# A change to a kernel

A Trainium2 kernel in Tile for eight cores. Each change is traced through the code before it is run; then its result is given, and at the end why.

## The inputs

From the reference program:

~~~python
D_MODEL = 2048
BATCH = 1
SEQ = 256
DEPTH = 1
CHUNK = 64
Q_BLOCK = 128
FOX_HEADS = 8
FOX_HEAD_DIM = 128
FOX_WIDTH = FOX_HEADS * FOX_HEAD_DIM
HG_HEADS = 8
HG_KEY_DIM = 128
HG_VAL_DIM = 128
HG_KW = HG_HEADS * HG_KEY_DIM
HG_VW = HG_HEADS * HG_VAL_DIM
PEER_HEADS = 8
PEER_NKEYS = 128
PEER_EXPERTS = PEER_NKEYS * PEER_NKEYS
PEER_DKEY = 256
PEER_HALF = PEER_DKEY // 2
PEER_TOPK = 16
PEER_TOK_BLOCK = 128
EPS = 1e-6
SPLIT_SIZES = (FOX_WIDTH, FOX_WIDTH, FOX_WIDTH, FOX_HEADS,
               HG_KW, HG_KW, HG_VW, HG_VW,
               D_MODEL, D_MODEL)
N_IN = sum(SPLIT_SIZES)
kernel_name = "fox_hgrn2_peer_gated_hybrid"
_drawn_inputs = setup_float32
def setup_float32(seed: int = 0) -> dict:
    key = jax.random.key(0)
    ks = jax.random.split(key, 16)
    f32 = jnp.float32
    nrm = lambda k, shape, s: (jax.random.normal(k, shape, f32) * s)
    return {
        "x": nrm(ks[0], (BATCH, SEQ, D_MODEL), 1.0),
        "norm1_g": 1.0 + nrm(ks[1], (DEPTH, D_MODEL), 0.02),
        "w_in": nrm(ks[2], (DEPTH, D_MODEL, N_IN), D_MODEL ** -0.5),
        "fox_f_bias": 2.0 + nrm(ks[3], (DEPTH, FOX_HEADS), 0.1),
        "hg_lb_logits": nrm(ks[4], (DEPTH + 1, HG_KW), 0.1),
        "hg_norm_g": 1.0 + nrm(ks[5], (DEPTH, HG_VW), 0.02),
        "w_a_up": nrm(ks[6], (DEPTH, FOX_WIDTH, D_MODEL), FOX_WIDTH ** -0.5),
        "w_b_up": nrm(ks[7], (DEPTH, HG_VW, D_MODEL), HG_VW ** -0.5),
        "w_o": nrm(ks[8], (DEPTH, D_MODEL, D_MODEL), D_MODEL ** -0.5),
        "norm2_g": 1.0 + nrm(ks[9], (DEPTH, D_MODEL), 0.02),
        "peer_wq": nrm(ks[10], (DEPTH, D_MODEL, PEER_HEADS * PEER_DKEY), D_MODEL ** -0.5),
        "peer_keys": nrm(ks[11], (DEPTH, PEER_HEADS, 2, PEER_NKEYS, PEER_HALF), PEER_HALF ** -0.5),
        "peer_u": nrm(ks[12], (DEPTH, PEER_EXPERTS, D_MODEL), D_MODEL ** -0.5),
        "peer_v": nrm(ks[13], (DEPTH, PEER_EXPERTS, D_MODEL), (PEER_HEADS * PEER_TOPK) ** -0.5),
        "norm_f_g": 1.0 + nrm(ks[14], (D_MODEL,), 0.02),
    }
def setup_float32(seed=0):
    import zlib
    import numpy as np
    out = dict(_drawn_inputs(seed))
    spreads = {}
    factors = {'norm1_g': 4.518,
     'fox_f_bias': 3.882,
     'hg_lb_logits': 8.0,
     'hg_norm_g': 21.357,
     'norm2_g': 64.0,
     'norm_f_g': 7.763}
    for name, (base, spread) in spreads.items():
        noise = np.random.default_rng([zlib.crc32(name.encode()), seed]).standard_normal(out[name].shape)
        drawn = base * np.exp(spread * noise) if base else spread * noise
        out[name] = __import__('jax').numpy.asarray(drawn.astype(out[name].dtype))
    for name, factor in factors.items():
        out[name] = (out[name] * factor).astype(out[name].dtype)
    return out
def setup_inputs():
    return {k: jnp.asarray(v).astype(jnp.bfloat16) for k, v in setup_float32(0).items()}
~~~

## The kernel

This version passes the check below.

~~~python
from contextlib import ExitStack
import numpy as np
import ml_dtypes
import concourse.bass as bass
import concourse.tile as tile
from concourse import mybir
BF = mybir.dt.bfloat16
F32 = mybir.dt.float32
U8 = mybir.dt.uint8
U32 = mybir.dt.uint32
ALU = mybir.AluOpType
AF = mybir.ActivationFunctionType
AX = mybir.AxisListType
RG = [list(range(8))]
EPS = 1e-6
NEG = -1.0e30
S4, S8 = 24, 7
ALL = ("core_a", "core_b", "hbm")
def input_shard_spec():
    return {
        "hg_lb_logits": (None, ALL),
        "hg_norm_g": (None, ALL),
        "fox_f_bias": (None, ALL),
        "w_a_up": (None, None, ALL),
        "w_b_up": (None, None, ALL),
        "w_o": (None, None, ALL),
        "norm2_g": (None, ALL),
        "peer_wq": (None, None, ALL),
        "peer_keys": (None, ALL, None, None, None),
        "peer_u": (None, ALL, None),
        "peer_v": (None, ALL, None),
    }
def _tables():
    idx = np.arange(128)
    ident = np.eye(128)
    sel = np.zeros((128, 64))
    sel[idx, idx % 16] = 1
    sel[idx, 32 + 16 + idx % 16] = 1
    cm = np.where(idx[None] <= idx[:, None], 0.0, NEG)
    tri = (idx[:, None] <= idx[None]).astype(np.float32)
    cb = np.concatenate([ident, np.tile(idx[None], (128, 1)), cm, tri, sel], axis=1).astype(ml_dtypes.bfloat16)
    s, t = idx[:, None], idx[None]
    ms = []
    for h in (64, 32, 16, 8):
        same = s // (2 * h) == t // (2 * h)
        ms.append(same & (s % (2 * h) < h) & (t % (2 * h) >= h))
    ms.append((s // 8 == t // 8) & (s <= t))
    cu = np.concatenate(ms, axis=1).astype(np.uint8)
    return cb, cu
def kernel(tc, ins, outs):
    E = mybir.EngineType
    with tc.manual_schedule(engines={E.PE, E.Activation, E.DVE, E.SP, E.Pool}):
        _body(tc, ins, outs)
def _body(tc, ins, outs):
    nc = tc.nc
    cb_np, cu_np = _tables()
    cb_d = nc.inline_tensor(cb_np, name="tab_cb")
    cu_d = nc.inline_tensor(cu_np, name="tab_cu")
    V, S, G, T = nc.vector, nc.scalar, nc.gpsimd, nc.tensor
    class Exchange:
        def __init__(self, dests):
            self.cm = tc.collective(replica_groups=RG, shared_outs=[d for d in dests], sems=len(dests))
            self.cc = self.cm.__enter__()
            self.n = 0
        def send(self, o, i, kind, pat, sizes=None):
            sem = self.cc.sems[self.n]
            self.n += 1
            inc = self.cc.remote_dma_broadcast_einops(o, i, remote_sem=sem, sizes=sizes, **{kind: pat})
            return sem, inc, o
        def wait(self, h):
            self.cc.wait_inc(h[0], h[1], acquire=[h[2]])
        def close(self):
            self.cm.__exit__(None, None, None)
    with ExitStack() as top:
        const = top.enter_context(tc.sbuf_pool(name="const", bufs=1))
        psum = top.enter_context(tc.psum_pool(name="psum", bufs=1))
        long = top.enter_context(tc.sbuf_pool(name="long", bufs=1))
        big = top.enter_context(tc.sbuf_pool(name="big", bufs=1))
        nbig = [0]
        def slot(shape, dt=BF, tag="s4", bufs=S4):
            nbig[0] += 1
            return big.tile(shape, dt, name=f"{tag}_{nbig[0]}", tag=tag, bufs=bufs)
        def s8(shape, dt=BF):
            return slot(shape, dt, "s8", S8)
        nps = [0]
        def ps(shape, dt=F32, tag="ps", bufs=6):
            nps[0] += 1
            return psum.tile(shape, dt, name=f"ps{nps[0]}", tag=tag, bufs=bufs)
        epa = ExitStack()
        pa = epa.enter_context(tc.sbuf_pool(name="pa", bufs=1, side="right"))
        cb = const.tile([128, 576], BF, name="cb")
        cu = pa.tile([128, 5, 128], U8, name="cu")
        ident, iota, cmask = (cb[:, i * 128 : i * 128 + 128] for i in range(3))
        sel = [cb[:, 512:544], cb[:, 544:576]]
        loads = []
        def ld(out, in_, win=0, after=None):
            h = nc.sync.dma_start(out=out, in_=in_)
            for name in ([loads[-win]] if win else []) + ([after.ins.name] if after is not None else []):
                tc.add_manual_dep(
                    h.ins, name,
                    mybir.DependencyInfo(mybir.DependencyClass.Sync, mybir.DependencyReason.DATA),
                    reason="bounds the loads in flight",
                )
            loads.append(h.ins.name)
        xn = s8([128, 2, 2048])
        x0 = ins["x"][0]
        ld(cb[:], cb_d[:, :])
        ld(xn[:, 0, :], x0[0:128, :])
        g1n = pa.tile([16, 128], BF, name="g1n")
        S.dma_start(out=g1n[:], in_=ins["norm1_g"][0].rearrange("(k p) -> k p", p=128))
        ld(xn[:, 1, :], x0[128:256, :])
        lbl = pa.tile([128, 2], BF, name="lbl")
        S.dma_start(out=lbl[:], in_=ins["hg_lb_logits"][:, :].rearrange("l k -> k l"))
        fb = pa.tile([128, 1], BF, name="fb")
        S.dma_start(out=fb[:], in_=ins["fox_f_bias"][:, :].to_broadcast([128, 1]))
        pid = nc.sync.partition_id()
        w0 = ins["w_in"][0].rearrange("(k p) n -> p k n", p=128)
        W = {}
        def wload(name, off, stride, n, win=0):
            t = slot([128, 16, n]) if n == 128 else s8([128, 16, n])
            for h in range(1 if n < 256 else 2):
                ks = slice(0, 16) if n < 256 else slice(h * 8, h * 8 + 8)
                ld(t[:, ks, :], w0[:, ks, bass.ds(pid * stride + off, n)], win=win)
            W[name] = t
        wload("hf", 3080 + 1024, 128, 128)
        wload("hq", 3080, 128, 128)
        wload("ga", 7176, 256, 256)
        wfv = pa.tile([128, 16, 129], BF, name="w_fv")
        ld(wfv[:, :, 0:128], w0[:, :, bass.ds(pid * 128 + 2048, 128)])
        ld(wfv[:, :, 128:129], w0[:, :, bass.ds(pid + 3072, 1)])
        wload("fq", 0, 128, 128)
        wload("fk", 1024, 128, 128)
        ld(cu[:].rearrange("p a b -> p (a b)"), cu_d[:, :])
        wload("hi", 3080 + 2048, 128, 128)
        gbc = pa.tile([128, 128], BF, name="gbc")
        ld(gbc[:], ins["hg_norm_g"][:, :].to_broadcast([128, 128]))
        wload("hg", 3080 + 3072, 128, 128)
        wload("gb", 9224, 256, 256, 2)
        wa = slot([128, 8, 256])
        ld(wa[:], ins["w_a_up"][0].rearrange("(k p) n -> p k n", p=128), win=2)
        wb = slot([128, 8, 256])
        ld(wb[:], ins["w_b_up"][0].rearrange("(k p) n -> p k n", p=128), win=2)
        u0 = ins["peer_u"][0]
        v0 = ins["peer_v"][0]
        UN = {}
        PT = (1, 2, 3)
        def uload(i, after=None):
            UN[i] = slot([128, 2048])
            u = u0[i * 128 : i * 128 + 128, :]
            if i not in PT:
                uv = u.rearrange("(m j) (a f) -> a j m f", m=4, a=4)
                for a in range(4):
                    ld(
                        UN[i][a * 32 : a * 32 + 32, :].rearrange("p (m f) -> p m f", m=4), uv[a],
                        win=0 if after is not None else 8, after=after if a == 0 else None,
                    )
            else:
                ld(UN[i][:], u, win=5 if i == 1 else 2, after=after)
        UT = {}
        def uhalf(i, g, act):
            if g == 0:
                UT[i] = slot([128, 16, 128])
            tp = ps([128, 8, 128], BF, tag="tr", bufs=2)
            un = UN[i][:].rearrange("p (q k) -> p k q", k=16)
            for k in range(8):
                T.transpose(tp[:, k, :], un[:, g * 8 + k], ident)
            if act:
                S.copy(UT[i][:, g * 8 : g * 8 + 8, :], tp[:])
            else:
                V.tensor_copy(UT[i][:, g * 8 : g * 8 + 8, :], tp[:])
        def ublocks(i):
            UT[i] = slot([128, 8, 128, 2])
            V.transpose(
                UT[i][:].rearrange("p k j s -> p (k j s)").bitcast(U32).rearrange("p (k m j) -> p m k j", k=8, m=4),
                UN[i][:].bitcast(U32).rearrange("p (m q k) -> p m k q", m=4, k=8),
            )
        def ut(i, k):
            return UT[i][:, k, :] if i in PT else UT[i][:, k // 2, :, k % 2]
        xo = long.tile([128, 2, 256], BF, name="xo")
        g2 = long.tile([128, 2], BF, name="g2")
        kn = long.tile([128, 2, 128], BF, name="kn")
        oaA = slot([128, 8, 256])
        obA = slot([128, 8, 256])
        mgA = [slot([128, 8, 256]) for _ in range(2)]
        hiA = [slot([128, 8, 256]) for _ in range(2)]
        ssA = long.tile([8, 256], F32, name="ssA")
        x1A = long.tile([128, 8, 64], BF, name="x1A")
        X1 = Exchange([oaA[:], obA[:], mgA[0][:], mgA[1][:], hiA[0][:], hiA[1][:], ssA[:], x1A[:]])
        neghalf = const.tile([128, 2], F32, name="neghalf")
        G.memset(neghalf[:], -0.5)
        onesf = const.tile([128, 128], F32, name="onesf")
        G.memset(onesf[:], 1.0)
        ones = const.tile([128, 1], BF, name="ones")
        G.memset(ones[:], 1.0)
        one_t = pa.tile([128, 256], F32, name="one_t")
        G.memset(one_t[:], 1.0)
        AT = pa.tile([128, 3, 128], BF, name="AT")
        G.memset(AT[:], 0.0)
        identf = const.tile([128, 128], F32, name="identf")
        G.tensor_copy(identf[:], ident)
        trif = pa.tile([128, 128], F32, name="trif")
        G.tensor_copy(trif[:], cb[:, 384:512])
        ident2 = const.tile([128, 128], BF, name="ident2")
        iota8 = const.tile([128, 128, 8], BF, name="iota8")
        S.preload_act_table_set("sigmoid_and_others")
        junk = slot([128, 2048])
        ss1 = pa.tile([128, 2], F32, name="ss1")
        for tt in range(2):
            S.activation(junk[:], xn[:, tt, :], AF.Square, accum_out=ss1[:, tt : tt + 1])
        g1p = ps([128, 16], BF)
        g1T = pa.tile([128, 16], F32, name="g1T")
        hT = s8([128, 16, 256])
        ms1 = pa.tile([128, 2], F32, name="ms1")
        rstd = pa.tile([128, 2], F32, name="rstd")
        for tt in range(2):
            for g in range(2):
                xp = ps([128, 8, 128], BF)
                for kk in range(8):
                    k = g * 8 + kk
                    T.transpose(xp[:, kk, :], xn[:, tt, k * 128 : k * 128 + 128], ident)
                if tt + g == 0:
                    T.transpose(g1p[:], g1n[:], ident[:16, :16])
                    V.tensor_copy(g1T[:], g1p[:])
                if tt + g == 2:
                    V.tensor_scalar(ms1[:], ss1[:], 1.0 / 2048, EPS, ALU.mult, ALU.add)
                V.tensor_tensor(
                    hT[:, g * 8 : g * 8 + 8, tt * 128 : tt * 128 + 128],
                    xp[:],
                    g1T[:, g * 8 : g * 8 + 8].unsqueeze(2).to_broadcast([128, 8, 128]),
                    ALU.mult,
                )
        G.tensor_tensor(rstd[:], ms1[:], neghalf[:], ALU.pow)
        lbd = pa.tile([128, 1], F32, name="lbd")
        V.tensor_tensor(lbd[:], lbl[:, 0:1], lbl[:, 1:2], ALU.subtract)
        lb = pa.tile([128, 1], F32, name="lb")
        S.activation(lb[:], lbd[:], AF.Sigmoid)
        oml = pa.tile([128, 1], F32, name="oml")
        V.tensor_scalar(oml[:], lb[:], -1.0, 1.0, ALU.mult, ALU.add)
        noml = pa.tile([128, 1], F32, name="noml")
        V.tensor_scalar(noml[:], lb[:], 1.0, None, ALU.subtract)
        fbf = pa.tile([128, 1], F32, name="fbf")
        V.tensor_copy(fbf[:], fb[:])
        def z_cols(w, c0=0):
            p = ps([128, 256])
            for k in range(16):
                T.matmul(p[:], lhsT=w[:, k, c0 : c0 + 128], rhs=hT[:, k, :], start=k == 0, stop=k == 15)
            return p
        def z_rows(w, n):
            p = ps([128, 2, n])
            for tt in range(2):
                for k in range(16):
                    T.matmul(
                        p[:, tt, :], lhsT=hT[:, k, tt * 128 : tt * 128 + 128], rhs=w[:, k, :n],
                        start=k == 0, stop=k == 15,
                    )
            return p
        phf = ps([128, 256])
        rstdh = pa.tile([128, 2], F32, name="rstdh")
        dg = pa.tile([128, 2, 128], F32, name="dg")
        rbp = ps([128, 256])
        for k in range(16):
            T.matmul(phf[:], lhsT=W["hf"][:, k, :], rhs=hT[:, k, :], start=k == 0, stop=k == 15)
            if k == 11:
                for tt in range(2):
                    G.tensor_scalar(dg[:, tt, :], identf[:], rstd[:, tt : tt + 1], None, ALU.mult)
                    T.matmul(
                        rbp[:, tt * 128 : tt * 128 + 128], lhsT=onesf[:], rhs=dg[:, tt, :], start=True, stop=True
                    )
        rbc = pa.tile([128, 256], F32, name="rbc")
        V.tensor_copy(rbc[:], rbp[:])
        zhf = pa.tile([128, 256], F32, name="zhf")
        V.tensor_tensor(zhf[:], phf[:], rbc[:], ALU.mult)
        sgf = pa.tile([128, 256], F32, name="sgf")
        S.activation(sgf[:], zhf[:], AF.Sigmoid)
        V.tensor_scalar(rstdh[:], rstd[:], 0.5, None, ALU.mult)
        G.tensor_scalar(ident2[:], ident, 2.0, None, ALU.mult)
        fg = pa.tile([128, 256], F32, name="fg")
        V.tensor_scalar(fg[:], sgf[:], oml[:], lb[:], ALU.mult, ALU.add)
        kin = pa.tile([128, 256], F32, name="kin")
        V.tensor_scalar(kin[:], sgf[:], noml[:], oml[:], ALU.mult, ALU.add)
        p = z_cols(W["hq"])
        zhq = pa.tile([128, 256], F32, name="zhq")
        V.tensor_tensor(zhq[:], p[:], rbc[:], ALU.mult)
        sgq = pa.tile([128, 256], F32, name="sgq")
        S.activation(sgq[:], zhq[:], AF.Sigmoid)
        S.preload_act_table_set("natural_log_exp_and_others")
        logf = pa.tile([128, 256], F32, name="logf")
        S.activation(logf[:], fg[:], AF.Ln)
        b = pa.tile([128, 256], F32, name="b")
        V.tensor_tensor_scan(b[:], one_t[:], logf[:], 0.0, ALU.mult, ALU.add)
        th = {}
        def gate_z(nme, ct):
            if nme not in th:
                th[nme] = (
                    slot([128, 2, 256], F32, "s2", 4),
                    slot([128, 2, 256], F32, "s2", 4),
                )
            p = z_cols(W[nme], ct * 128)
            V.tensor_tensor(th[nme][0][:, ct, :], p[:], rbc[:], ALU.mult)
        def gate_t(nme, ct):
            z, t = th[nme]
            S.activation(t[:, ct, :], z[:, ct, :], AF.Tanh, scale=0.5)
        gate_z("ga", 0)
        gate_z("ga", 1)
        pfv = z_rows(wfv, 129)
        zf = pa.tile([128, 2], F32, name="zf")
        V.tensor_tensor(zf[:], pfv[:, :, 128], rstd[:], ALU.mult)
        V.tensor_scalar(zf[:], zf[:], fbf[:], None, ALU.add)
        az = pa.tile([128, 2], F32, name="az")
        S.activation(az[:], zf[:], AF.Abs)
        S.activation(az[:], az[:], AF.Exp, scale=-1.0)
        S.activation(az[:], az[:], AF.Ln, bias=1.0)
        zneg = pa.tile([128, 2], F32, name="zneg")
        V.tensor_scalar(zneg[:], zf[:], -1.0, 0.0, ALU.mult, ALU.max)
        qin = pa.tile([128, 256], F32, name="qin")
        G.tensor_tensor(qin[:], zhq[:], sgq[:], ALU.mult)
        G.tensor_copy(iota8[:], iota.unsqueeze(2).to_broadcast([128, 128, 8]))
        fv = pa.tile([128, 2, 128], BF, name="fv")
        for tt in range(2):
            S.activation(fv[:, tt, :], pfv[:, tt, 0:128], AF.Copy, scale=rstd[:, tt : tt + 1])
        nlf = pa.tile([128, 2], F32, name="nlf")
        nlb = pa.tile([128, 2, 128], F32, name="nlb")
        LV = (128, 64, 32, 16, 8)
        DE = s8([128, 7, 256], F32)
        EE = s8([128, 7, 256], F32)
        XX = slot([128, 7, 256])
        def blk(ap, h):
            return ap.rearrange("p (n s h) -> p n s h", s=2, h=h)
        b8 = b[:].rearrange("p (n h) -> p n h", h=8)
        mid8 = b8[:, :, 3:4].to_broadcast([128, 32, 8])
        for li, h in enumerate(LV):
            bb = blk(b[:], h)
            dd = blk(DE[:, li, :], h)
            nb = 128 // h
            mid = bb[:, :, 0, h - 1 : h].to_broadcast([128, nb, h])
            V.tensor_tensor(dd[:, :, 1, :], bb[:, :, 1, :], mid, ALU.subtract)
            V.tensor_tensor(dd[:, :, 0, :], mid, bb[:, :, 0, :], ALU.subtract)
            if li == 0:
                V.tensor_tensor(nlf[:], zneg[:], az[:], ALU.add)
                for tt in range(2):
                    G.tensor_scalar(nlb[:, tt, :], onesf[:], nlf[:, tt : tt + 1], None, ALU.mult)
            if li in (1, 3):
                S.activation(EE[:, li - 1 : li + 1, :], DE[:, li - 1 : li + 1, :], AF.Exp)
        S.activation(EE[:, 4, :], DE[:, 4, :], AF.Exp)
        G.tensor_tensor(DE[:, 5, :].rearrange("p (n h) -> p n h", h=8), b8, mid8, ALU.subtract)
        G.tensor_tensor(DE[:, 6, :].rearrange("p (n h) -> p n h", h=8), mid8, b8, ALU.subtract)
        V.tensor_scalar(DE[:, 5:7, :], DE[:, 5:7, :], 80.0, None, ALU.min)
        S.activation(EE[:, 5:7, :], DE[:, 5:7, :], AF.Exp)
        S.preload_act_table_set("exp_and_others")
        p = z_cols(W["fq"])
        qT = pa.tile([128, 256], BF, name="qT")
        V.tensor_tensor(qT[:], p[:], rbc[:], ALU.mult)
        p = z_cols(W["fk"])
        for li, h in enumerate(LV):
            ee, xx = blk(EE[:, li, :], h), blk(XX[:, li, :], h)
            V.tensor_tensor(xx[:, :, 1, :], ee[:, :, 1, :], blk(qin[:], h)[:, :, 1, :], ALU.mult)
            V.tensor_tensor(xx[:, :, 0, :], ee[:, :, 0, :], blk(kin[:], h)[:, :, 0, :], ALU.mult)
        G.tensor_tensor(XX[:, 5, :], EE[:, 5, :], qin[:], ALU.mult)
        G.tensor_tensor(XX[:, 6, :], EE[:, 6, :], kin[:], ALU.mult)
        kT = pa.tile([128, 256], BF, name="kT")
        V.scalar_tensor_tensor(kT[:], p[:], 128.0**-0.5, rbc[:], ALU.mult, ALU.mult)
        SP = ps([128, 384])
        T.matmul(SP[:, 0:128], lhsT=ident, rhs=cmask, start=True, stop=False)
        T.matmul(SP[:, 256:384], lhsT=ident, rhs=cmask, start=False, stop=False)
        for o in (0, 128):
            T.matmul(SP[:, o : o + 128], lhsT=nlb[:, 0, :], rhs=trif[:], start=False, stop=False)
        T.matmul(SP[:, 256:384], lhsT=nlb[:, 0, :], rhs=onesf[:], start=False, stop=False)
        T.matmul(SP[:, 256:384], lhsT=nlb[:, 1, :], rhs=trif[:], start=False, stop=False)
        T.matmul(SP[:, 0:128], lhsT=qT[:, 0:128], rhs=kT[:, 0:128], start=False, stop=False)
        T.matmul(SP[:, 128:384], lhsT=qT[:, 128:256], rhs=kT[:], start=False, stop=True)
        pl0 = ps([128, 3, 128])
        T.matmul(pl0[:, 2, :], lhsT=XX[:, 0, 0:128], rhs=XX[:, 0, 128:256], start=True, stop=True)
        pls = [ps([128, 2, 2, 128]) for _ in range(2)]
        for m in range(5):
            lk, lq = (m + 1, m + 1) if m < 4 else (6, 5)
            for tt in range(2):
                c = slice(tt * 128, tt * 128 + 128)
                T.matmul(
                    pl0[:, tt, :] if m == 4 else pls[m // 2][:, m % 2, tt, :],
                    lhsT=XX[:, lk, c], rhs=XX[:, lq, c], start=True, stop=True,
                )
        phi = z_rows(W["hi"], 128)
        spv = [SP[:, 0:128], SP[:, 128:384]]
        pes, lss, nms = {}, {}, {}
        for tt in (1, 0):
            n = 128 * (tt + 1)
            nm = pa.tile([128, 1], F32, name=f"nm{tt}")
            V.tensor_reduce(nm[:], spv[tt], axis=AX.X, op=ALU.max, negate=True)
            pes[tt] = pa.tile([128, 256], F32, name=f"pe{tt}")
            lss[tt] = pa.tile([128, 1], F32, name=f"ls{tt}")
            S.activation(pes[tt][:, :n], spv[tt], AF.Exp, bias=nm[:], accum_out=lss[tt][:])
        def score(m):
            V.copy_predicated(AT[:, 0:2, :], cu[:, m, :].unsqueeze(1).to_broadcast([128, 2, 128]), pl0[:, 0:2, :] if m == 4 else pls[m // 2][:, m % 2])
        score(0)
        score(1)
        for tt in (1, 0):
            n = 128 * (tt + 1)
            rl = pa.tile([128, 1], F32, name=f"rl{tt}")
            V.reciprocal(rl[:], lss[tt][:])
            nms[tt] = pa.tile([128, 256], BF, name=f"pn{tt}")
            V.tensor_scalar(nms[tt][:, :n], pes[tt][:, :n], rl[:], None, ALU.mult)
        score(2)
        score(3)
        pT = pa.tile([128, 3, 128], BF, name="pT")
        ptp = ps([128, 3, 128], BF, tag="tr", bufs=2)
        for tt in (1, 0):
            for kt in range(tt + 1):
                T.transpose(ptp[:, tt + kt, :], nms[tt][:, kt * 128 : kt * 128 + 128], ident)
        V.tensor_copy(pT[:], ptp[:])
        score(4)
        V.tensor_copy(AT[:, 2, :], pl0[:, 2, :])
        hv = pa.tile([128, 2, 128], BF, name="hv")
        for tt in range(2):
            V.tensor_scalar(hv[:, tt, :], phi[:, tt, :], rstd[:, tt : tt + 1], None, ALU.mult)
        def z_hg(tt):
            p = ps([128, 128])
            for k in range(16):
                T.matmul(
                    p[:], lhsT=hT[:, k, tt * 128 : tt * 128 + 128], rhs=W["hg"][:, k, :],
                    start=k == 0, stop=k == 15,
                )
            return p
        phg = [z_hg(0)]
        oa_p = ps([128, 256])
        T.matmul(oa_p[:, :128], lhsT=fv[:, 0, :], rhs=pT[:, 0, :], start=True, stop=True)
        T.matmul(oa_p[:, 128:], lhsT=fv[:, 0, :], rhs=pT[:, 1, :], start=True, stop=False)
        T.matmul(oa_p[:, 128:], lhsT=fv[:, 1, :], rhs=pT[:, 2, :], start=False, stop=True)
        oa = pa.tile([128, 256], BF, name="oa")
        S.copy(oa[:], oa_p[:])
        h_oa = X1.send(oaA[:], oa[:], "repeat", "R p f -> S p R f")
        phg.append(z_hg(1))
        thg = pa.tile([128, 2, 128], F32, name="thg")
        zg = pa.tile([128, 2, 128], F32, name="zg")
        gs = pa.tile([128, 2, 128], F32, name="gs")
        for tt in range(2):
            S.activation(thg[:, tt, :], phg[tt][:], AF.Tanh, scale=rstdh[:, tt : tt + 1])
            V.scalar_tensor_tensor(zg[:, tt, :], phg[tt][:], rstdh[:, tt : tt + 1], gbc[:], ALU.mult, ALU.mult)
        po = ps([128, 2, 128])
        T.matmul(po[:, 0, :], lhsT=AT[:, 0, :], rhs=hv[:, 0, :], start=True, stop=True)
        T.matmul(po[:, 1, :], lhsT=AT[:, 2, :], rhs=hv[:, 0, :], start=True, stop=False)
        T.matmul(po[:, 1, :], lhsT=AT[:, 1, :], rhs=hv[:, 1, :], start=False, stop=True)
        sso = pa.tile([128, 2], F32, name="sso")
        for tt in range(2):
            S.activation(junk[:, :128], po[:, tt, :], AF.Square, accum_out=sso[:, tt : tt + 1])
        V.tensor_scalar(sso[:], sso[:], 1.0 / 128, EPS, ALU.mult, ALU.add)
        ro = pa.tile([128, 2], F32, name="ro")
        G.tensor_tensor(ro[:], sso[:], neghalf[:], ALU.pow)
        ob = pa.tile([128, 2, 128], BF, name="ob")
        obp = ps([128, 256], BF, tag="tr", bufs=2)
        for tt in range(2):
            V.scalar_tensor_tensor(gs[:, tt, :], thg[:, tt, :], 1.0, zg[:, tt, :], ALU.add, ALU.mult)
            V.scalar_tensor_tensor(ob[:, tt, :], po[:, tt, :], ro[:, tt : tt + 1], gs[:, tt, :], ALU.mult, ALU.mult)
        gate_t("ga", 0)
        gate_t("ga", 1)
        gate_z("gb", 0)
        gate_t("gb", 0)
        for tt in range(2):
            T.transpose(obp[:, tt * 128 : tt * 128 + 128], ob[:, tt, :], ident)
        obT = pa.tile([128, 256], BF, name="obT")
        ob_done = V.tensor_copy(obT[:], obp[:])
        wo = s8([128, 16, 256])
        wov = ins["w_o"][0].rearrange("(k p) n -> p k n", p=128)
        ld(wo[:, 0:8, :], wov[:, 0:16:2, :], after=ob_done)
        ld(wo[:, 8:16, :], wov[:, 1:16:2, :])
        ld(xo[:], x0.rearrange("(t p) d -> p t d", p=128)[:, :, bass.ds(pid * 256, 256)])
        ld(g2[:], ins["norm2_g"][0].rearrange("(p k) -> p k", k=2))
        ld(kn[:], ins["peer_keys"][0, 0].rearrange("c n d -> n c d"))
        h_ob = X1.send(obA[:], obT[:], "repeat", "R p f -> S p R f")
        gate_z("gb", 1)
        gate_t("gb", 1)
        X1.wait(h_oa)
        X1.wait(h_ob)
        def up(w, oA, ct):
            p = ps([128, 256])
            for r in range(8):
                T.matmul(
                    p[:], lhsT=w[:, r, ct * 128 : ct * 128 + 128], rhs=oA[:, r, :],
                    start=r == 0, stop=r == 7,
                )
            return p
        h_mg, m1 = [], []
        for ct in range(2):
            m1.append(pa.tile([128, 256], F32, name=f"m1{ct}"))
            p = up(wa, oaA, ct)
            V.scalar_tensor_tensor(m1[ct][:], th["ga"][1][:, ct, :], 1.0, p[:], ALU.add, ALU.mult)
        for ct in range(2):
            m2 = pa.tile([128, 256], F32, name=f"m2{ct}")
            p = up(wb, obA, ct)
            V.scalar_tensor_tensor(m2[:], th["gb"][1][:, ct, :], 1.0, p[:], ALU.add, ALU.mult)
            mg = pa.tile([128, 256], BF, name=f"mg{ct}")
            mg_done = V.tensor_tensor(mg[:], m1[ct][:], m2[:], ALU.add)
            h_mg.append(X1.send(mgA[ct][:], mg[:], "repeat", "R p f -> S p R f"))
        epa.close()
        for h in h_mg:
            X1.wait(h)
        g2h = long.tile([128, 2], F32, name="g2h")
        V.tensor_scalar(g2h[:], g2[:], 0.5, None, ALU.mult)
        wq = s8([128, 16, 256])
        wqv = ins["peer_wq"][0].rearrange("(p k) n -> p k n", k=16)
        for h in range(2):
            ld(wq[h * 64 : h * 64 + 64], wqv[h * 64 : h * 64 + 64], after=mg_done if h == 0 else None)
        pb = top.enter_context(tc.sbuf_pool(name="pb", bufs=1, side="right", reuse_waits="tile"))
        x1s = pb.tile([128, 8, 64], BF, name="x1s")
        sq = pb.tile([128, 2, 256], BF, name="sq")
        px, h_hi = [ps([128, 256]) for _ in range(2)], []
        def residual(dt):
            for tt in range(2):
                T.matmul(
                    px[dt][:, tt * 128 : tt * 128 + 128], lhsT=xo[:, tt, dt:256:2], rhs=ident2[:],
                    start=False, stop=False,
                )
        def wo_part(dt, ct):
            for r in range(8):
                T.matmul(
                    px[dt][:], lhsT=wo[:, ct * 8 + r, dt:256:2], rhs=mgA[ct][:, r, :],
                    start=ct == 0 and r == 0, stop=ct == 1 and r == 7,
                )
        def x1_out(dt):
            hi = pb.tile([128, 256], BF, name=f"hi{dt}")
            hi_done = V.tensor_scalar(hi[:], px[dt][:], g2h[:, dt : dt + 1], None, ALU.mult)
            S.activation(sq[:, dt, :], px[dt][:], AF.Square, scale=0.5)
            h_hi.append(X1.send(hiA[dt][:], hi[:], "repeat", "R (i k) f -> S (R i) k f", {"k": 8}))
            V.tensor_scalar(
                x1s[:].rearrange("p s (d t r) -> p d t s r", d=2, t=2)[:, dt],
                px[dt][:].rearrange("p (t s r) -> p t s r", t=2, s=8),
                0.5, None, ALU.mult,
            )
            return hi_done
        wo_part(0, 0)
        wo_part(1, 0)
        residual(0)
        residual(1)
        wo_part(0, 1)
        x1_out(0)
        wo_part(1, 1)
        hi_done = x1_out(1)
        for i in range(8):
            uload(i, after=hi_done if i == 0 else None)
        ssp = ps([1, 256])
        for dt in range(2):
            T.matmul(ssp[:], lhsT=ones[:], rhs=sq[:, dt, :], start=dt == 0, stop=dt == 1)
        ssr = pb.tile([1, 256], F32, name="ssr")
        S.copy(ssr[:], ssp[:])
        h_ss = X1.send(ssA[:], ssr[:], "repeat", "R p f -> S (R p) f")
        h_x1 = X1.send(x1A[:], x1s[:], "rearrange", "R p S f -> S p R f")
        for h in (*h_hi, h_ss, h_x1):
            X1.wait(h)
        X1.close()
        kTk = long.tile([128, 2, 128], BF, name="kTk")
        kp = ps([128, 2, 128], BF)
        for c in range(2):
            T.transpose(kp[:, c, :], kn[:, c, :], ident)
        V.tensor_copy(kTk[:], kp[:])
        qh = pb.tile([128, 2, 256], BF, name="qh")
        ql = pb.tile([128, 2, 256], BF, name="ql")
        pq = [ps([128, 256]) for _ in range(2)]
        for dt in range(2):
            for c in range(2):
                for k in range(dt, 16, 2):
                    T.matmul(
                        pq[c][:], lhsT=wq[:, k, c * 128 : c * 128 + 128], rhs=hiA[dt][:, k // 2, :],
                        start=k == 0, stop=k == 15,
                    )
        for c in range(2):
            S.copy(qh[:, c, :], pq[c][:])
            if c == 0:
                ublocks(0)
            V.tensor_tensor(ql[:, c, :], pq[c][:], qh[:, c, :], ALU.subtract)
        for i in range(8, 16):
            uload(i)
        gf = pb.tile([32, 2048], BF, name="gf")
        ld(gf[:], ins["norm_f_g"][None, :].to_broadcast([32, 2048]))
        Vt = {}
        def vload(i, h):
            if h == 0:
                Vt[i] = slot([128, 2048])
            c = slice(h * 1024, h * 1024 + 1024)
            ld(Vt[i][:, c], v0[i * 128 : i * 128 + 128, c], win=3)
        for i in range(3):
            vload(i, 0)
        rt = pb.tile([128, 96], BF, name="rt")
        GR = s8([128, 2, 8, 256])
        Gr = [GR[:, t] for t in range(2)]
        FO = s8([128, 2, 2048])
        rcv = [pb.tile([128, 2, 512], BF, name=f"rcv{dc}") for dc in range(3)]
        rl0 = pb.tile([128, 512], BF, name="rl0")
        rl1 = [pb.tile([128, 256], BF, name=f"rl1{h}") for h in range(2)]
        rfA = pb.tile([128, 2, 1], F32, name="rfA")
        X2 = Exchange(
            [rt[:], Gr[0], Gr[1]]
            + [rcv[dc][:].rearrange("p a b -> p (a b)") for dc in range(3)]
            + [rl0[:], rl1[0][:], rl1[1][:]]
            + [FO[:, :, c : c + 256] for c in range(0, 2048, 256)]
            + [rfA[:]]
        )
        r2tp = ps([128, 2])
        for tt in range(2):
            T.matmul(r2tp[:, tt : tt + 1], lhsT=ssA[:, tt * 128 : tt * 128 + 128], rhs=onesf[:8, 0:1], start=True, stop=True)
        r2t = pb.tile([128, 2], F32, name="r2t")
        V.tensor_scalar(r2t[:], r2tp[:], 1.0 / 2048, EPS, ALU.mult, ALU.add)
        G.tensor_tensor(r2t[:], r2t[:], neghalf[:], ALU.pow)
        sps = []
        for tt in range(2):
            tsl = slice(tt * 128, tt * 128 + 128)
            sp = ps([128, 2, 128])
            for c in range(2):
                T.matmul(sp[:, c, :], lhsT=qh[:, c, tsl], rhs=kTk[:, c, :], start=True, stop=False)
                T.matmul(sp[:, c, :], lhsT=ql[:, c, tsl], rhs=kTk[:, c, :], start=False, stop=True)
            sps.append(sp)
        d2 = pb.tile([128, 2, 128], F32, name="d2")
        for tt in range(2):
            G.tensor_scalar(d2[:, tt, :], identf[:], r2t[:, tt : tt + 1], None, ALU.mult)
        r2b = pb.tile([128, 256], F32, name="r2b")
        rsrc = pb.tile([16, 8, 96], BF, name="rsrc")
        R = [dict() for _ in range(2)]
        def rt_tile(name, shape, dt=F32):
            for tt in range(2):
                R[tt][name] = pb.tile(shape, dt, name=f"{name}{tt}")
        rt_tile("sc", [128, 2, 128])
        rt_tile("mx", [128, 2, 16])
        rt_tile("mi", [128, 2, 16], U32)
        rt_tile("s2", [128, 2, 128])
        rt_tile("mif", [128, 2, 16], BF)
        rt_tile("cand", [128, 16, 16])
        rt_tile("bv", [128, 16])
        rt_tile("pos", [128, 16], U32)
        rt_tile("cd2", [128, 256])
        rt_tile("ab", [128, 2, 16], U32)
        rt_tile("abf", [128, 2, 16], BF)
        rt_tile("nm", [128, 1])
        rt_tile("ge", [128, 16])
        rt_tile("gl", [128, 1])
        rt_tile("pk", [128, 3, 16], BF)
        rt_tile("oh0", [128, 16, 16], BF)
        rt_tile("oh1", [128, 16, 16], BF)
        def route():
            V.tensor_copy(R[0]["sc"][:], sps[0][:])
            S.copy(R[1]["sc"][:], sps[1][:])
            cc = [(tt, c) for tt in range(2) for c in range(2)]
            for tt, c in cc:
                V.max(R[tt]["mx"][:, c, 0:8], R[tt]["sc"][:, c, :])
            for tt, c in cc:
                V.match_replace(R[tt]["s2"][:, c, :], R[tt]["mx"][:, c, 0:8], R[tt]["sc"][:, c, :], -3.0e38)
            for tt, c in cc:
                V.max(R[tt]["mx"][:, c, 8:16], R[tt]["s2"][:, c, :])
            for tt in range(2):
                V.tensor_tensor(
                    R[tt]["cand"][:],
                    R[tt]["mx"][:, 0, :].unsqueeze(2).to_broadcast([128, 16, 16]),
                    R[tt]["mx"][:, 1, :].unsqueeze(1).to_broadcast([128, 16, 16]),
                    ALU.add,
                )
            cf2 = [R[tt]["cand"][:].rearrange("p a b -> p (a b)") for tt in range(2)]
            yield
            for tt in range(2):
                V.max(R[tt]["bv"][:, 0:8], cf2[tt])
            for tt in range(2):
                V.match_replace(R[tt]["cd2"][:], R[tt]["bv"][:, 0:8], cf2[tt], -3.0e38)
            for tt in range(2):
                V.max(R[tt]["bv"][:, 8:16], R[tt]["cd2"][:])
            for tt in range(2):
                V.tensor_scalar(R[tt]["nm"][:], R[tt]["bv"][:, 0:1], r2t[:, tt : tt + 1], -1.0, ALU.mult, ALU.mult)
            yield
            for tt in range(2):
                V.max_index(R[tt]["pos"][:, 0:8], R[tt]["bv"][:, 0:8], cf2[tt])
                V.max_index(R[tt]["pos"][:, 8:16], R[tt]["bv"][:, 8:16], R[tt]["cd2"][:])
            for tt in range(2):
                r = R[tt]
                V.tensor_single_scalar(r["ab"][:, 0, :], r["pos"][:], 4, ALU.logical_shift_right)
                V.tensor_single_scalar(r["ab"][:, 1, :], r["pos"][:], 15, ALU.bitwise_and)
                V.tensor_copy(r["abf"][:], r["ab"][:])
            def places(c, e):
                for tt in range(2):
                    e.tensor_tensor(
                        R[tt][f"oh{c}"][:],
                        iota[:, :16].unsqueeze(1).to_broadcast([128, 16, 16]),
                        R[tt]["abf"][:, c, :].unsqueeze(2).to_broadcast([128, 16, 16]),
                        ALU.is_equal,
                    )
            def picked(c, tt, e):
                oh = R[tt][f"oh{c}"]
                e.tensor_tensor(oh[:], oh[:], R[tt]["mif"][:, c, :].unsqueeze(1).to_broadcast([128, 16, 16]), ALU.mult)
            def indices(c, tt):
                with nc.allow_low_precision(reason="integers up to 127"):
                    V.tensor_reduce(R[tt]["pk"][:, c, :], R[tt][f"oh{c}"][:], axis=AX.X, op=ALU.add)
            places(1, V)
            for tt in range(2):
                r = R[tt]
                S.activation(
                    r["ge"][:], r["bv"][:], AF.Exp, bias=r["nm"][:], scale=r2t[:, tt : tt + 1], accum_out=r["gl"][:]
                )
            yield
            for tt, c in cc:
                V.max_index(R[tt]["mi"][:, c, 0:8], R[tt]["mx"][:, c, 0:8], R[tt]["sc"][:, c, :])
                V.max_index(R[tt]["mi"][:, c, 8:16], R[tt]["mx"][:, c, 8:16], R[tt]["s2"][:, c, :])
                if c == 1:
                    V.tensor_copy(R[tt]["mif"][:], R[tt]["mi"][:])
                    picked(1, tt, G)
                    V.reciprocal(R[tt]["gl"][:], R[tt]["gl"][:])
                    S.activation(R[tt]["pk"][:, 2, :], R[tt]["ge"][:], AF.Copy, scale=R[tt]["gl"][:])
            places(0, V)
            for tt in range(2):
                picked(0, tt, V)
            for tt in range(2):
                indices(0, tt)
            for tt in range(2):
                indices(1, tt)
            yield
            for tt in range(2):
                rp = ps([16, 3, 128], BF)
                for j in range(3):
                    T.transpose(rp[:, j, :], R[tt]["pk"][:, j, :], ident)
                (V.tensor_copy if tt == 0 else S.copy)(
                    rsrc[:].rearrange("p s (j t r) -> p t j s r", j=3, t=2)[:, tt],
                    rp[:].rearrange("p j (s r) -> p j s r", s=8),
                )
            X2.wait(X2.send(rt[:], rsrc[:], "rearrange", "R p S f -> S (R p) f"))
            yield
            OJ = s8([128, 4, 128, 8])
            OI = s8([128, 4, 128, 8])
            Gs = s8([128, 2, 8, 256])
            def bc(j, q):
                return rt[:, j * 32 + q * 8 : j * 32 + q * 8 + 8].unsqueeze(1).to_broadcast([128, 128, 8])
            def onehot(t, j, q):
                V.tensor_tensor(t[:, q], iota8[:], bc(j, q), ALU.is_equal)
            def weigh(q, e):
                e.tensor_tensor(OI[:, q], OI[:, q], bc(2, q), ALU.mult)
            def gates(h):
                gsv = Gs[:, h].rearrange("p s (i r) -> p r s i", r=16)
                for g in range(4):
                    gp = ps([128, 4, 128])
                    for j in range(4):
                        t = h * 16 + g * 4 + j
                        T.matmul(
                            gp[:, j, :], lhsT=OJ[:, t // 8, :, t % 8], rhs=OI[:, t // 8, :, t % 8],
                            start=True, stop=True,
                        )
                    S.copy(gsv[:, g * 4 : g * 4 + 4].rearrange("p t s i -> p t (s i)"), gp[:])
                X2.wait(X2.send(Gr[h], Gs[:, h], "rearrange", "R p S f -> S p R f"))
            for q in range(2):
                onehot(OJ, 1, q)
                onehot(OI, 0, q)
                weigh(q, V)
            yield
            onehot(OI, 0, 2)
            weigh(2, G)
            yield
            gates(0)
            yield
            onehot(OI, 0, 3)
            weigh(3, G)
            yield
            onehot(OJ, 1, 2)
            yield
            onehot(OJ, 1, 3)
            yield
            gates(1)
            yield
        steps = route()
        H = s8([128, 16, 256])
        hz = {}
        def hid(i, ks):
            i2, ii = divmod(i, 2)
            if i not in hz:
                hz[i] = hz[i - 1] if ii else ps([128, 2, 256])
            p = hz[i]
            for k in ks:
                T.matmul(
                    p[:, ii, :], lhsT=ut(i, k), rhs=hiA[k % 2][:, k // 2, :],
                    start=k == 0, stop=k == 15,
                )
        zs = {}
        def hid_scale(i2):
            zs[i2] = slot([128, 2, 256], F32, "s2", 4)
            r2v = r2b[:].unsqueeze(1).to_broadcast([128, 2, 256])
            if i2 < 6:
                S.copy(zs[i2][:], hz[i2 * 2][:])
                G.tensor_tensor(zs[i2][:], zs[i2][:], r2v, ALU.mult)
            else:
                V.tensor_tensor(zs[i2][:], hz[i2 * 2][:], r2v, ALU.mult)
        def hid_act(i2):
            S.activation(H[:, i2 * 2 : i2 * 2 + 2, :], zs[i2][:], AF.Gelu_apprx_tanh)
        A = s8([128, 16, 256])
        hv5 = H[:].rearrange("p i (t q r) -> p t i q r", t=2, q=8)
        av5 = A[:].rearrange("p i (t q r) -> p t i q r", t=2, q=8)
        def gate(t, i0, n):
            isl = slice(i0, i0 + n)
            grv = Gr[t].rearrange("p q (i r) -> p i q r", r=16)
            V.tensor_tensor(av5[:, t, isl], hv5[:, t, isl], grv[:, isl], ALU.mult)
        def step():
            next(steps, None)
        mid = {5: [None], 9: [None], 13: [None]}
        plan = {
            0: [None, 4], 1: [None, 5], 2: [None], 5: [6, 7, 8, 9], 6: [None, 10, 11], 7: [None, 12], 9: [None, 13],
            10: [None, 14], 11: [None, 15],
        }
        def run_plan(qs):
            for q in qs:
                if q is None:
                    step()
                else:
                    ublocks(q)
        step()
        for i in range(16):
            if i + 1 in PT:
                uhalf(i + 1, 0, True)
            hid(i, range(8))
            if i + 1 in PT:
                uhalf(i + 1, 1, True)
            run_plan(mid.get(i, ()))
            hid(i, range(8, 16))
            if i == 0:
                r2p = ps([128, 256])
                for tt in range(2):
                    T.matmul(
                        r2p[:, tt * 128 : tt * 128 + 128], lhsT=onesf[:], rhs=d2[:, tt, :], start=True, stop=True
                    )
                S.copy(r2b[:], r2p[:])
            if i + 3 < 16:
                vload(i + 3, 0)
            if i >= 13:
                for j in range((i - 13) * 6, min(16, (i - 13) * 6 + 6)):
                    vload(j, 1)
            run_plan(plan.get(i, ()))
            if i % 2 == 1:
                hid_scale(i // 2)
                if i >= 3:
                    hid_act(i // 2 - 1)
            if i == 13:
                gate(0, 0, 4)
                gate(0, 4, 4)
            if i == 14:
                gate(0, 8, 4)
                gate(1, 0, 4)
                gate(1, 4, 4)
        hid_act(7)
        for _ in steps:
            pass
        gate(0, 12, 2)
        gate(0, 14, 2)
        gate(1, 8, 4)
        gate(1, 12, 4)
        ssf = pb.tile([32, 8], F32, name="ssf")
        fj = pb.tile([32, 256], BF, name="fj")
        rf = pb.tile([32, 1], F32, name="rf")
        def resid(dc):
            pp = [ps([32, 256]) for _ in range(2)]
            for h in range(2):
                for dt in range(2):
                    T.matmul(
                        pp[h][:].rearrange("p (c d) -> p d c", d=2)[:, dt],
                        lhsT=x1A[:, dc * 2 + h, dt * 32 : dt * 32 + 32], rhs=ident, start=dt == 0, stop=False,
                    )
            return pp
        def vpart(tt, c0, n):
            p = ps([128, n])
            for i in range(16):
                T.matmul(
                    p[:], lhsT=A[:, i, tt * 128 : tt * 128 + 128], rhs=Vt[i][:, c0 : c0 + n],
                    start=i == 0, stop=i == 15,
                )
            return p
        def total(pp, h, tt, src):
            T.matmul(pp[h][:], lhsT=sel[tt], rhs=src, start=False, stop=tt == 1)
        def norm_out(pp, dc, hs):
            fins = {h: slot([32, 256], BF, "fin", 4) for h in hs}
            def square(h):
                S.activation(fj[:], pp[h][:], AF.Square, accum_out=ssf[:, dc * 2 + h : dc * 2 + h + 1])
            def scale(h):
                V.tensor_tensor(fins[h][:], pp[h][:], gf[:, dc * 512 + h * 256 : dc * 512 + h * 256 + 256], ALU.mult)
            if len(hs) == 2:
                square(0)
                scale(1)
                square(1)
                scale(0)
            else:
                square(hs[0])
                scale(hs[0])
            for h in hs:
                c = dc * 512 + h * 256
                done.append(
                    X2.send(FO[:, :, c : c + 256], fins[h][:], "repeat", "R (t p) f -> S (R p) t f", {"t": 2})
                )
        def a2a(dst, src):
            X2.wait(X2.send(dst, src, "rearrange", "R (S p) f -> S (R p) f"))
        done = []
        def finish(dc):
            pp = resid(dc)
            for h in range(2):
                for t2 in range(2):
                    total(pp, h, t2, rcv[dc][:, t2, h * 256 : h * 256 + 256])
            norm_out(pp, dc, (0, 1))
        snd = [slot([128, 2, 512], BF, "s2", 4) for _ in range(3)]
        for tt, dc in ((0, 0), (0, 1), (1, 0), (1, 1), (0, 2), (1, 2)):
            p = vpart(tt, dc * 512, 512)
            if tt == 0:
                V.tensor_copy(snd[dc][:, tt, :], p[:])
            else:
                S.copy(snd[dc][:, tt, :], p[:])
                a2a(rcv[dc][:].rearrange("p a b -> p (a b)"), snd[dc][:].rearrange("p a b -> p (a b)"))
            if dc == 2:
                finish(tt)
        s0 = slot([128, 2, 512], BF, "s2", 4)
        p = vpart(0, 1536, 512)
        V.tensor_copy(s0[:, 0, :], p[:])
        finish(2)
        a2a(rl0[:], s0[:, 0, :])
        pp = resid(3)
        p = vpart(1, 1536, 256)
        V.tensor_copy(s0[:, 1, 0:256], p[:])
        a2a(rl1[0][:], s0[:, 1, 0:256])
        p = vpart(1, 1792, 256)
        V.tensor_copy(s0[:, 1, 256:512], p[:])
        a2a(rl1[1][:], s0[:, 1, 256:512])
        for h in range(2):
            total(pp, h, 0, rl0[:, h * 256 : h * 256 + 256])
        for h in range(2):
            total(pp, h, 1, rl1[h][:])
            norm_out(pp, 3, (h,))
        V.tensor_reduce(rf[:], ssf[:], axis=AX.X, op=ALU.add)
        V.tensor_scalar(rf[:], rf[:], 1.0 / 2048, EPS, ALU.mult, ALU.add)
        G.tensor_tensor(rf[:], rf[:], neghalf[:32, :1], ALU.pow)
        done.append(X2.send(rfA[:], rf[:], "repeat", "R (t p) f -> S (R p) t f", {"t": 2}))
        for h in done:
            X2.wait(h)
        X2.close()
        ov = outs[0][0].rearrange("(t p) d -> p t d", p=128)
        OO = s8([128, 2, 2048])
        for tt in range(2):
            for h in range(2):
                c = slice(h * 1024, h * 1024 + 1024)
                if tt + h < 2:
                    V.tensor_scalar(OO[:, tt, c], FO[:, tt, c], rfA[:, tt, :], None, ALU.mult)
                else:
                    S.activation(OO[:, tt, c], FO[:, tt, c], AF.Copy, scale=rfA[:, tt, :])
                nc.sync.dma_start(out=ov[:, tt, c], in_=OO[:, tt, c])
~~~

## The check

Each version is built for the chip and then run in the instruction-level simulator with its race detector on. The run must end, and the outputs must be finite and agree with the reference within bounds. A version can fail by a data race, a semaphore race, a deadlock, NaN or inf, wrong values, a read of memory that it has not written, or a refusal by the build. The simulator fills memory that was never written with NaN and refuses most reads of bytes that still belong to an earlier tile. Tile gives a tile its slot at its first write; tiles of one tag take their slots in the order in which the code first writes them, while other ready work may be reordered; a deadlock over slots is found when the kernel is built.

## Change 1, to the kernel above

~~~diff
--- before.py
+++ after.py
@@ -143,7 +143,7 @@
         u0 = ins["peer_u"][0]
         v0 = ins["peer_v"][0]
         UN = {}
-        PT = (1, 2, 3)
+        PT = (1, 2)
         def uload(i, after=None):
             UN[i] = slot([128, 2048])
             u = u0[i * 128 : i * 128 + 128, :]
@@ -490,6 +490,9 @@
             mg = pa.tile([128, 256], BF, name=f"mg{ct}")
             mg_done = V.tensor_tensor(mg[:], m1[ct][:], m2[:], ALU.add)
             h_mg.append(X1.send(mgA[ct][:], mg[:], "repeat", "R p f -> S p R f"))
+        warm = ps([128, 256])
+        for k in range(6):
+            T.matmul(warm[:], lhsT=hT[:, k, 0:128], rhs=hT[:, k, :], start=True, stop=True)
         epa.close()
         for h in h_mg:
             X1.wait(h)
@@ -698,6 +701,7 @@
                     picked(1, tt, G)
                     V.reciprocal(R[tt]["gl"][:], R[tt]["gl"][:])
                     S.activation(R[tt]["pk"][:, 2, :], R[tt]["ge"][:], AF.Copy, scale=R[tt]["gl"][:])
+            yield
             places(0, V)
             for tt in range(2):
                 picked(0, tt, V)
@@ -742,14 +746,13 @@
                 onehot(OI, 0, q)
                 weigh(q, V)
             yield
+            gates(0)
+            yield
             onehot(OI, 0, 2)
             weigh(2, G)
             yield
-            gates(0)
-            yield
             onehot(OI, 0, 3)
             weigh(3, G)
-            yield
             onehot(OJ, 1, 2)
             yield
             onehot(OJ, 1, 3)
@@ -789,10 +792,10 @@
             V.tensor_tensor(av5[:, t, isl], hv5[:, t, isl], grv[:, isl], ALU.mult)
         def step():
             next(steps, None)
-        mid = {5: [None], 9: [None], 13: [None]}
+        mid = {8: [None], 12: [None]}
         plan = {
-            0: [None, 4], 1: [None, 5], 2: [None], 5: [6, 7, 8, 9], 6: [None, 10, 11], 7: [None, 12], 9: [None, 13],
-            10: [None, 14], 11: [None, 15],
+            0: [3, None, 4], 1: [None, 5, 6], 2: [None], 3: [7, 8], 4: [None], 8: [9, 10, 11, 12], 9: [None, 13, 14],
+            12: [None, 15], 13: [None], 14: [None], 15: [None],
         }
         def run_plan(qs):
             for q in qs:
~~~

### Trace

1. The hunks in order:
 - `PT` loses 3, so `UN[3]`/`UT[3]` (tag s4) move to the block layout.
 - `warm`, a `ps` bank, takes six matmuls that read `hT` (tag s8).
 - A `yield` is added before `places(0, V)`.
 - `gates(0)` moves ahead of `onehot(OI, 0, 2)`, and the yield after `weigh(3, G)` goes.
 - `mid`/`plan` are rewritten: different trips for `step()` and `ublocks`.

2. Is expert block 3 still consistent? With 3 outside `PT`, `uload(3)` makes four loads of 32 partitions. `ublocks(3)` fills `UT[3]` as [128, 8, 128, 2], and `ut(3, k)` reads `UT[i][:, k // 2, :, k % 2]`. `uhalf` runs only for 1 and 2. Writer and reader agree.

3. Is each `UT[i]` written before `hid(i)`? UT0 comes before the loop, UT1 and UT2 from `uhalf` in trips 0 and 1. Plan 0 gives 3 and 4, plan 1 gives 5 and 6, plan 3 gives 7 and 8, plan 8 gives 9 to 12, plan 9 gives 13 and 14, plan 12 gives 15. Each is in an earlier trip than its use.

4. Can tag s4, 24 slots, lock up? Two hold `hiA`. Before trip 0: UN1 to UN15 (15), UT0, Vt0 to Vt2, total 19. In trip 0 UT1 makes 20, the end of UN1 19, the end of UT0 18, Vt3 19, then UT3 and UT4 peak at 20 each. Trip 8: the end of UT8 gives 18, Vt11 19, four `ublocks` peak at 20. Trip 12: Vt15 brings 19, UT15 peaks at 20. With `hiA` that is 22, and each needed release is earlier in the code. No slot cycle.

5. Is `warm` legal? Output [128, 256] fp32 is 1 KiB in one bank, and the operands are bf16 in SBUF. `hT` is written long before. Nothing reads `warm`; every matmul has `start=True`. The Trainium skill's PSUM page says matmul writes land in issue order, so the six rewrites need no wait. `hT` sits in `big`, not `pa`, so `epa.close()` leaves it alone, and its slot is only held slightly longer. This place closes.

6. Does the new generator order keep `OJ` and `OI` right? `gates(0)` uses t from 0 to 15, thus q = 0 and 1, all written by the preceding segment. `gates(1)` needs q = 2 and 3: OI2 in segment 9, OI3 with OJ2 in segment 10, OJ3 in segment 11. The dataflow inside `route()` holds.

7. On which trips do the segments run? There are twelve:
 - 1 candidates, 2 values, 3 positions and `places(1, V)`, 4 `mi`, 5 indices, 6 the `rt` exchange;
 - 7 onehots for q = 0 and 1, 8 `gates(0)`, 9 OI2, 10 OI3 and OJ2, 11 OJ3, 12 `gates(1)`.
 Calls to `step()`: before the loop 1; plan 0 is 2; plan 1 is 3; plan 2 is 4; plan 4 is 5; mid 8 is 6; plan 9 is 7; mid 12 is 8; plan 12 is 9; plan 13 is 10; plan 14 is 11; plan 15 is 12.
 So `gates(0)` runs in the middle of trip 12 and `gates(1)` at the end of trip 15.

8. Do the readers of `Gr` come later? `if i == 13` reads `Gr[0]`, after the wait in segment 8. But `if i == 14` issues `gate(1, 0, 4)` and `gate(1, 4, 4)`, which read `Gr[1]`. Its only writer is `X2.send(Gr[h], Gs[:, h], ...)` with h = 1, and its only `X2.wait` stands beside it, in segment 12 on trip 15. In the old schedule that was `mid[13]`, call 12, ahead of trip 14. Now both reads stand before send and wait.

9. Could anything else hold trip 14 back? VectorE takes its queue in order, and these reads precede the exchange in the code, so dependency tracking sees no earlier send or wait for `GR[:, 1]`. The finished wait covers `Gr[0]` alone. `GR` reuses an s8 slot of an earlier tile; its second half has no write under this name. A peer's remote write could also land with nothing ordering it against the reads, but the missing write comes first.

10. The deciding fault is certain on every schedule: `av5[:, 1, 0:8]` is computed from bytes nobody has delivered. An unordered remote write into `Gr[1]` ranks second, and wrong values would follow if neither were caught. The forecast is a read of unwritten or foreign bytes.

Verdict before the run: it reads memory that it has not written, or goes out of bounds (chance of passing: 3 in 100).

### Result

The version read memory that it had not written, or went out of bounds.

~~~text
concourse.bass_interp.WorkerFailure: Worker process crashed during simulation: 4 (exit code 1), 7 (exit code 1)
Worker 4 raised RuntimeError: Attempt to read data for sbuf tensor s8_49_938 (id: 141) accessed memory that's potentially conflicting with
- s8_4_129 (line 82, id: 14)
(The other workers' errors are in this exception's `raised`, and on stderr.)
~~~

## Trying a fix

Step 8 found it. By creation order `s8_49_938` is `GR`, and `s8_4_129` is `W["ga"]`, an earlier tile of tag s8. The reads are `gate(1, 0, 4)` and `gate(1, 4, 4)`; they must follow segment 12, so they move behind the draining loop. Workers 4 and 7 crashed.

~~~diff
--- before.py
+++ after.py
@@ -835,6 +835,4 @@
             if i == 14:
                 gate(0, 8, 4)
-                gate(1, 0, 4)
-                gate(1, 4, 4)
         hid_act(7)
         for _ in steps:
@@ -842,4 +840,6 @@
         gate(0, 12, 2)
         gate(0, 14, 2)
+        gate(1, 0, 4)
+        gate(1, 4, 4)
         gate(1, 8, 4)
         gate(1, 12, 4)
~~~

Every read of `Gr[1]` now follows its send and wait, and every block of `A` is still written once before `vpart`. `A` now takes its s8 slot while `OJ`, `OI` and `Gs` live: with `GR`, `FO` and `H` that makes exactly seven, and `wq` is long finished. The reads of `Gr[0]` already follow segment 8. The remaining risk is a fault in the moved exchanges that the crash hid. Chance of passing: 88 in 100.

The patched version passed the check.

The run confirms that the read of undelivered bytes is gone and that no second fault showed; the patched version was not run on a chip. The patch cures the order and keeps every line of the change. It gives up issuing the two `gate(1, ...)` products in trip 14, ahead of the work of trip 15. A second `None` in `plan[14]` would also put segment 12 before them; that is untested.

## Why change 1 failed

A declared wait, in the form used here, executes nothing and holds no engine: this core's later accesses of the acquired buffer wait for the count, not its earlier ones. The two reads of `Gr[1]` were issued before that wait, so nothing held them. In the old kernel `mid[13]` made call 12, ahead of trip 14, and that protected the same lines.

On a chip (not run) the code's order would multiply by leftover weights, or by data arriving meanwhile: real harm.

The trace in hindsight. The forecast was right. Step 8 decided it, resting on step 7's count: twelve segments, call 11 in trip 14, call 12 in trip 15; the recount agrees. Step 4's totals (19 before trip 0, peaks of 20, 22 with `hiA`) also come out the same. Step 9's reuse of an s8 slot is confirmed by the message. The second fault that it raised, a peer's write unordered with the reads, is not shown by this message; the patched version lacks it, since its reads follow the acquire. Step 10 claims too much with "certain on every schedule" and "nobody": a peer that is ahead may already have delivered its slice, as step 9 itself allows. What is certain is that nothing orders the reads after the delivery. The slot and `warm` doubts are settled for the build and simulator by the patched version, which keeps those edits.

To carry over. When a change alters which trip runs each segment of a generator, recount the `step()` calls and check that every reader of an exchanged buffer is still issued after the segment holding its send and `X2.wait`.
